# A change to a kernel

A Trainium2 kernel in Tile. Each change is traced through the code before it is run; then its result is given, and at the end why.

## The reference

~~~python
import numpy as np
def setup_inputs():
    batch, heads, seq, dim = 8, 8, 512, 64
    return {
        "q": np.random.randn(batch, heads, seq, dim).astype(np.float32),
        "k": np.random.randn(batch, heads, seq, dim).astype(np.float32),
    }
def reference(q: np.ndarray, k: np.ndarray) -> np.ndarray:
    scale = 1.0 / np.sqrt(q.shape[-1])
    return (np.einsum('bhqd,bhkd->bhqk', q, k) * scale).astype(np.float32)
import numpy as _np_drawn
_drawn = setup_inputs
def setup_inputs():
    _np_drawn.random.seed(56809997)
    return _drawn()
~~~

## The kernel

This version passes the check below.

~~~python
import concourse.bass as bass
import concourse.tile as tile
from concourse import bass_utils, mybir
def kernel_body(
    tc: tile.TileContext,
    q: bass.AP,
    k: bass.AP,
    out: bass.AP,
):
    nc = tc.nc
    B, H, S, D = q.shape
    scale = 1.0 / (D ** 0.5)
    P = 128
    UNITS = B // 2
    N = H
    M = P // (2 * H)
    R = S // M
    J = R // 2
    RO = 8
    U = S // RO
    JP = J // 2
    JJ = J // RO // 2
    W = 8
    IW = W // JJ
    TILES = N // 2
    CHUNKS = 4
    SLOTS = 12
    PAIRS = RO
    f32 = mybir.dt.float32
    bf16 = mybir.dt.bfloat16
    mult = mybir.AluOpType.mult
    names = ["ready", "room", "moved", "zeroed", "ident", "turn", "pe_act", "pe_dve",
             "free0", "free1", "free2", "out_act", "out_dve", "staged"]
    sem = {name: nc.alloc_semaphore(name) for name in names}
    load_sems = [nc.alloc_semaphore(f"load{n}") for n in range(2 * UNITS)]
    store_sems = [nc.alloc_semaphore(f"store{n}") for n in range(3)]
    q_r = q.rearrange("(v b) g (m j) d -> v (b g m) (j d)", b=2, j=R)
    k_r = k.rearrange("(v b) g (m j) d -> v (b g m) (j d)", b=2, j=R)
    out_r = out.rearrange("(v b) (t x h) (u i) k -> (v b t) (h u) x (i k)", b=2, x=2, h=2, i=RO)
    bigs = [nc.alloc_sbuf_tensor(f"big{n}", [P, 2, RO, S], f32)[:] for n in range(3)]
    xb = nc.alloc_sbuf_tensor("xb", [P, SLOTS * W, 2, D, 2], bf16)[:]
    xs = nc.alloc_sbuf_tensor("xs", [P, W, 2, D, 2], bf16)[:]
    kT = nc.alloc_sbuf_tensor("kT", [P, 2 * N, M, 2, J], bf16)[:]
    qz = nc.alloc_sbuf_tensor("qz", [P, 2 * N, RO, P], bf16)[:]
    identity = nc.alloc_sbuf_tensor("identity", [P, P], f32)[:]
    tp = nc.alloc_psum_tensor("tp", [P, W, P], f32)[:]
    pss = [nc.alloc_psum_tensor(f"ps{n}", [P, 2, S], f32)[:] for n in range(3)]
    def words(ap):
        return ap.bitcast(f32)
    def half(h):
        return slice(h * D, (h + 1) * D)
    kw = words(kT)
    qw = words(qz)
    xw = words(xb.rearrange("p w s d e -> p w (s d e)"))
    xsw = words(xs.rearrange("p w s d e -> p w (s d e)"))
    keys = kT.rearrange("p n m s j -> p n (m s j)")
    pe = nc.tensor
    def xf(v):
        return bigs[v % 3].rearrange("p x i k -> p (x i k)").rearrange(
            "p (x s c) -> p x s c", x=2, s=2)
    def load(v):
        for x, src in enumerate((k_r, q_r)):
            nc.sync.dma_start(out=xf(v)[:, x], in_=src[v].rearrange("p (s c) -> p s c", s=2)
                              ).then_inc(load_sems[2 * v + x], 16)
    with tc.tile_critical(no_gpsimd_drain=True):
        for v in range(UNITS - 1):
            load(v)
        pe.addr_align(bass.FETCH_BLOCK_INSTRUCTIONS, max_nops=0)
        for engine in (nc.scalar, nc.vector):
            engine.addr_align(bass.FETCH_BLOCK_INSTRUCTIONS // 2, max_nops=0)
    tc.close()
    tc.compile()
    nc.sync.wait_ge(sem["staged"], 1)
    load(UNITS - 1)
    def store_buffer(g):
        return bigs[(g + 1) % 3]
    for g in range(4 * UNITS):
        nc.sync.wait_ge(sem["out_act"], g + 1)
        nc.sync.sem_inc(sem["free0"], 1)
        nc.sync.wait_ge(sem["out_dve"], g + 1)
        nc.sync.sem_inc(sem["free1"], 1)
        nc.sync.dma_start(out=out_r[g], in_=store_buffer(g).rearrange("p x i k -> p x (i k)")
                          ).then_inc(store_sems[g % 3], 16)
    for n in range(3):
        nc.sync.wait_ge(store_sems[n], 16 * len(range(n, 4 * UNITS, 3)))
    nc.gpsimd.memset(identity, 0.0).then_inc(sem["ident"], 1)
    nc.gpsimd.wait_ge(sem["ident"], 1)
    nc.gpsimd.affine_select(out=identity, in_=identity, compare_op=mybir.AluOpType.not_equal,
                            fill=1.0, base=0, pattern=[[-1, P]], channel_multiplier=1
                            ).then_inc(sem["ident"], 1)
    def fill(c):
        if c > CHUNKS:
            nc.gpsimd.wait_ge(sem["turn"], c)
        w0 = c % SLOTS * W
        nc.gpsimd.tensor_copy(out=xs.rearrange("p w s d e -> p (w s d e)"),
                              in_=xb[:, w0:w0 + W].rearrange("p w s d e -> p (w s d e)")
                              ).then_inc(sem["ready"], 1)
    for v in range(UNITS):
        for x in range(2):
            w0 = (v * CHUNKS + 2 * x) % SLOTS * W
            nc.gpsimd.wait_ge(load_sems[2 * v + x], 16)
            if v == 3:
                nc.gpsimd.wait_ge(sem["turn"], CHUNKS)
            for s in range(2):
                src = xf(v)[:, x, s]
                dst = xb[:, w0:w0 + JP, s]
                if x == 0:
                    src = src.rearrange("p (j e d) -> p j e d", e=2, d=D)
                    dst = dst.rearrange("p j d e -> p j e d")
                else:
                    src = src.rearrange("p (j e i d) -> p j e i d", e=2, i=RO, d=D)
                    dst = dst.rearrange("p (i j) d e -> p j e i d", i=RO)
                cast = nc.gpsimd.tensor_copy(out=dst, in_=src)
                if s == 1 and v == 0:
                    cast.then_inc(sem["ready"], 2)
        nc.gpsimd.drain().then_inc(sem["staged" if v == 0 else "room"], 1)
        if v in (1, 2):
            fill(CHUNKS + v - 1)
    for g in range(2, CHUNKS * UNITS - 1):
        if g + CHUNKS < CHUNKS * UNITS:
            fill(g + CHUNKS)
        nc.gpsimd.wait_ge(store_sems[(g - 2) % 3], 16 * ((g - 2) // 3 + 1))
        nc.gpsimd.sem_inc(sem["room"], 1)
    def turn(src, dst):
        for w in range(W):
            ins = pe.transpose(out=dst[:, w], identity=identity, in_=src[:, w])
        ins.then_inc(sem["turn"], 1)
    def take(name, count=1):
        pe.wait_ge(sem[name], count).then_inc(sem[name], -count)
    def scores(n2, p):
        x, i = p // 4, p % 4 * 2
        take(f"free{p % 3}")
        ps = pss[p % 3]
        for w in range(2):
            ins = pe.matmul(out=ps[:, w, :],
                            lhsT=qz[:, bass.ds(n2 + x, 1), i + w].rearrange("p n c -> p (n c)"),
                            rhs=keys[:, bass.ds(n2 + x, 1)].rearrange("p n c -> p (n c)"),
                            start=True, stop=True)
        ins.then_inc(sem["pe_dve" if p % 2 else "pe_act"], 1)
    pe.wait_ge(sem["ident"], 2)
    first = [tp] + [ps.rearrange("p w (c k) -> p (w c) k", k=P) for ps in pss]
    for c in range(CHUNKS):
        take("ready")
        turn(xw[:, c * W:(c + 1) * W], first[c])
    pe.wait_ge(sem["moved"], 4 * CHUNKS).then_inc(sem["moved"], -3 * CHUNKS)
    for n in range(3):
        pe.sem_inc(sem[f"free{n}"], 1)
    with pe.Fori(0, CHUNKS * (UNITS - 1)) as g:
        take("moved", CHUNKS)
        take("room")
        n2 = g % (2 * TILES) * 2
        for p in range(3):
            scores(n2, p)
        take("ready")
        turn(xsw, tp)
        for p in range(3, PAIRS):
            scores(n2, p)
    take("moved", CHUNKS)
    with pe.Fori(CHUNKS * (UNITS - 1), CHUNKS * UNITS) as g:
        take("room")
        n2 = g % (2 * TILES) * 2
        for p in range(PAIRS):
            scores(n2, p)
    def move(copy, c, s, tile_):
        v, t = divmod(c, CHUNKS)
        n0 = v % 2 * N
        h0 = t % 2 * W
        if t < 2:
            src = tile_[half(s)].rearrange("d j (n h m) -> d h n m j", n=N, h=2)
        else:
            src = tile_[half(s)].rearrange("d (i jj) (n h m) -> d h i n m jj", jj=JJ, n=N, h=2)
            h0 = t % 2 * IW
        for h in range(2):
            if t < 2:
                dst = kw[half(h), n0:n0 + N, :, s, h0:h0 + W]
            else:
                dst = qw[half(h), n0:n0 + N, h0:h0 + IW, h * U // 2:(h + 1) * U // 2].rearrange(
                    "d n i (m s jj) -> d s i n m jj", s=2, jj=JJ)[:, s]
            copy(out=dst, in_=src[:, h]).then_inc(sem["moved"], 1)
    def evacuator(engine, copy, scaled, parity, done, drained):
        if parity:
            for v in range(2):
                engine.memset(qz[:, v * N:(v + 1) * N], 0.0).then_inc(sem["zeroed"], 1)
        for c in range(CHUNKS):
            engine.wait_ge(sem["turn"], c + 1)
            if c == 2:
                engine.wait_ge(sem["zeroed"], 2)
            move(copy, c, parity, first[c])
        count = 0
        for g in range(CHUNKS * UNITS):
            o = store_buffer(g)
            for p in range(parity, PAIRS, 2):
                x, i = p // 4, p % 4 * 2
                count += 1
                engine.wait_ge(done, count)
                scaled(o[:, x, i:i + 2, :], pss[p % 3]).then_inc(
                    sem[f"free{p % 3}"] if p < PAIRS - 2 else drained, 1)
                c = g + CHUNKS
                if p in (1, 2) and c < CHUNKS * UNITS:
                    engine.wait_ge(sem["turn"], c + 1)
                    move(copy, c, parity, tp)
    evacuator(nc.scalar, nc.scalar.copy,
              lambda o, ps: nc.scalar.mul(out=o, in_=ps, mul=scale),
              0, sem["pe_act"], sem["out_act"])
    evacuator(nc.vector, nc.vector.tensor_copy,
              lambda o, ps: nc.vector.tensor_scalar(out=o, in0=ps, scalar1=scale, scalar2=None,
                                                    op0=mult),
              1, sem["pe_dve"], sem["out_dve"])
_INS = ['q', 'k']
_OUTS = [((8, 8, 512, 512), 'float32')]
def kernel(**inputs):
    import numpy as _np
    import concourse.bacc as _bacc
    import concourse.tile as _tile
    from concourse import mybir as _mybir
    from concourse.bass_utils import run_bass_kernel_spmd as _run
    nc = _bacc.Bacc("TRN2", target_bir_lowering=False, num_devices=1)
    arrays, args = {}, []
    for name in _INS:
        a = _np.ascontiguousarray(inputs[name])
        if a.dtype.kind in "iu":
            a = a.astype(_np.int64)
        arrays[f"in_{name}_dram"] = a
        args.append(nc.dram_tensor(f"in_{name}_dram", a.shape, _mybir.dt.from_np(a.dtype), kind="ExternalInput").ap())
    for i, (shape, dtype) in enumerate(_OUTS):
        dt = _mybir.dt.from_np(_np.dtype(dtype))
        args.append(nc.dram_tensor(f"out_{i}_dram", shape, dt, kind="ExternalOutput").ap())
    with _tile.TileContext(nc) as tc:
        kernel_body(tc, *args)
    r = _run(nc, [arrays], core_ids=[0])
    got = tuple(r.results[0][f"out_{i}_dram"] for i in range(len(_OUTS)))
    return got[0]
~~~

## The check

Each version is built for the chip and then run in the instruction-level simulator with its race detector on. The run must end, and the outputs must be finite and agree with the reference within bounds. A version can fail by a data race, a semaphore race, a deadlock, NaN or inf, wrong values, a read of memory that it has not written, or a refusal by the build. The simulator fills memory that was never written with NaN and refuses most reads of bytes that still belong to an earlier tile. Tile gives a tile its slot at its first write; tiles of one tag take their slots in the order in which the code first writes them, while other ready work may be reordered; a deadlock over slots is found when the kernel is built.

## Change 1, to the kernel above

~~~diff
--- before.py
+++ after.py
@@ -30,7 +30,7 @@
     bf16 = mybir.dt.bfloat16
     mult = mybir.AluOpType.mult
     names = ["ready", "room", "moved", "zeroed", "ident", "turn", "pe_act", "pe_dve",
-             "free0", "free1", "free2", "out_act", "out_dve", "staged"]
+             "next", "free0", "free1", "free2", "out_act", "out_dve", "cast"]
     sem = {name: nc.alloc_semaphore(name) for name in names}
     load_sems = [nc.alloc_semaphore(f"load{n}") for n in range(2 * UNITS)]
     store_sems = [nc.alloc_semaphore(f"store{n}") for n in range(3)]
@@ -56,29 +56,26 @@
     keys = kT.rearrange("p n m s j -> p n (m s j)")
     pe = nc.tensor
     def xf(v):
-        return bigs[v % 3].rearrange("p x i k -> p (x i k)").rearrange(
+        return bigs[(0, 1, 2, 1)[v]].rearrange("p x i k -> p (x i k)").rearrange(
             "p (x s c) -> p x s c", x=2, s=2)
-    def load(v):
-        for x, src in enumerate((k_r, q_r)):
-            nc.sync.dma_start(out=xf(v)[:, x], in_=src[v].rearrange("p (s c) -> p s c", s=2)
-                              ).then_inc(load_sems[2 * v + x], 16)
+    def store_buffer(g):
+        return bigs[(0, 2, 1)[g % 3]]
+    def load(v, x):
+        nc.sync.dma_start(out=xf(v)[:, x],
+                          in_=(k_r, q_r)[x][v].rearrange("p (s c) -> p s c", s=2)
+                          ).then_inc(load_sems[2 * v + x], 16)
     with tc.tile_critical(no_gpsimd_drain=True):
         for v in range(UNITS - 1):
-            load(v)
-        pe.addr_align(bass.FETCH_BLOCK_INSTRUCTIONS, max_nops=0)
-        for engine in (nc.scalar, nc.vector):
-            engine.addr_align(bass.FETCH_BLOCK_INSTRUCTIONS // 2, max_nops=0)
+            for x in range(2):
+                load(v, x)
     tc.close()
     tc.compile()
-    nc.sync.wait_ge(sem["staged"], 1)
-    load(UNITS - 1)
-    def store_buffer(g):
-        return bigs[(g + 1) % 3]
-    for g in range(4 * UNITS):
+    for x in range(2):
+        nc.sync.wait_ge(sem["cast"], x + 1)
+        load(UNITS - 1, x)
+    for g in range(CHUNKS * UNITS):
         nc.sync.wait_ge(sem["out_act"], g + 1)
-        nc.sync.sem_inc(sem["free0"], 1)
-        nc.sync.wait_ge(sem["out_dve"], g + 1)
-        nc.sync.sem_inc(sem["free1"], 1)
+        nc.sync.wait_ge(sem["out_dve"], g + 1).then_inc(sem["next"], 1)
         nc.sync.dma_start(out=out_r[g], in_=store_buffer(g).rearrange("p x i k -> p x (i k)")
                           ).then_inc(store_sems[g % 3], 16)
     for n in range(3):
@@ -88,39 +85,48 @@
     nc.gpsimd.affine_select(out=identity, in_=identity, compare_op=mybir.AluOpType.not_equal,
                             fill=1.0, base=0, pattern=[[-1, P]], channel_multiplier=1
                             ).then_inc(sem["ident"], 1)
-    def fill(c):
-        if c > CHUNKS:
-            nc.gpsimd.wait_ge(sem["turn"], c)
+    def fill(copy, c):
         w0 = c % SLOTS * W
-        nc.gpsimd.tensor_copy(out=xs.rearrange("p w s d e -> p (w s d e)"),
-                              in_=xb[:, w0:w0 + W].rearrange("p w s d e -> p (w s d e)")
-                              ).then_inc(sem["ready"], 1)
+        copy(out=xs.rearrange("p w s d e -> p (w s d e)"),
+             in_=xb[:, w0:w0 + W].rearrange("p w s d e -> p (w s d e)")).then_inc(sem["ready"], 1)
+    def cast(v, x, s, j0, j1, dst):
+        src = xf(v)[:, x, s]
+        if x == 0:
+            src = src.rearrange("p (j e d) -> p j e d", e=2, d=D)[:, j0:j1]
+            dst = dst[:, :, s].rearrange("p j d e -> p j e d")
+        else:
+            src = src.rearrange("p (j e i d) -> p j e i d", e=2, i=RO, d=D)
+            dst = dst[:, :, s].rearrange("p (i j) d e -> p j e i d", i=RO)
+        return nc.gpsimd.tensor_copy(out=dst, in_=src)
     for v in range(UNITS):
         for x in range(2):
             w0 = (v * CHUNKS + 2 * x) % SLOTS * W
             nc.gpsimd.wait_ge(load_sems[2 * v + x], 16)
-            if v == 3:
+            if v == UNITS - 1 and x == 0:
                 nc.gpsimd.wait_ge(sem["turn"], CHUNKS)
-            for s in range(2):
-                src = xf(v)[:, x, s]
-                dst = xb[:, w0:w0 + JP, s]
-                if x == 0:
-                    src = src.rearrange("p (j e d) -> p j e d", e=2, d=D)
-                    dst = dst.rearrange("p j d e -> p j e d")
-                else:
-                    src = src.rearrange("p (j e i d) -> p j e i d", e=2, i=RO, d=D)
-                    dst = dst.rearrange("p (i j) d e -> p j e i d", i=RO)
-                cast = nc.gpsimd.tensor_copy(out=dst, in_=src)
-                if s == 1 and v == 0:
-                    cast.then_inc(sem["ready"], 2)
-        nc.gpsimd.drain().then_inc(sem["staged" if v == 0 else "room"], 1)
-        if v in (1, 2):
-            fill(CHUNKS + v - 1)
+            if v == 1 and x == 0:
+                cast(v, x, 0, 0, W, xs)
+                cast(v, x, 0, W, JP, xb[:, w0 + W:w0 + JP])
+                cast(v, x, 1, W, JP, xb[:, w0 + W:w0 + JP])
+                last = cast(v, x, 1, 0, W, xs)
+                last.then_inc(sem["ready"], 1)
+            else:
+                for s in range(2):
+                    last = cast(v, x, s, 0, JP, xb[:, w0:w0 + JP])
+                if v == 0:
+                    last.then_inc(sem["ready"], 2)
+            if v != 1 and x == 1:
+                nc.gpsimd.drain().then_inc(sem["room"], 1)
+            elif v == 1 and x == 0:
+                nc.gpsimd.drain().then_inc(sem["cast"], 1)
+            elif v == 1 and x == 1:
+                last.then_inc(sem["cast"], 1)
     for g in range(2, CHUNKS * UNITS - 1):
         if g + CHUNKS < CHUNKS * UNITS:
-            fill(g + CHUNKS)
-        nc.gpsimd.wait_ge(store_sems[(g - 2) % 3], 16 * ((g - 2) // 3 + 1))
-        nc.gpsimd.sem_inc(sem["room"], 1)
+            nc.gpsimd.wait_ge(sem["turn"], g + CHUNKS)
+            fill(nc.gpsimd.tensor_copy, g + CHUNKS)
+        nc.gpsimd.wait_ge(store_sems[(g - 2) % 3], 16 * ((g - 2) // 3 + 1)
+                          ).then_inc(sem["room"], 1)
     def turn(src, dst):
         for w in range(W):
             ins = pe.transpose(out=dst[:, w], identity=identity, in_=src[:, w])
@@ -129,9 +135,12 @@
         pe.wait_ge(sem[name], count).then_inc(sem[name], -count)
     def scores(n2, p):
         x, i = p // 4, p % 4 * 2
-        take(f"free{p % 3}")
+        if p != 1:
+            take(f"free{p % 3}" if p else "next")
         ps = pss[p % 3]
         for w in range(2):
+            if p == 0 and w == 1:
+                take("room")
             ins = pe.matmul(out=ps[:, w, :],
                             lhsT=qz[:, bass.ds(n2 + x, 1), i + w].rearrange("p n c -> p (n c)"),
                             rhs=keys[:, bass.ds(n2 + x, 1)].rearrange("p n c -> p (n c)"),
@@ -142,25 +151,20 @@
     for c in range(CHUNKS):
         take("ready")
         turn(xw[:, c * W:(c + 1) * W], first[c])
-    pe.wait_ge(sem["moved"], 4 * CHUNKS).then_inc(sem["moved"], -3 * CHUNKS)
-    for n in range(3):
-        pe.sem_inc(sem[f"free{n}"], 1)
-    with pe.Fori(0, CHUNKS * (UNITS - 1)) as g:
-        take("moved", CHUNKS)
-        take("room")
+    take("moved", 4 * CHUNKS)
+    for name in ("next", "free2"):
+        pe.sem_inc(sem[name], 1)
+    with pe.Fori(0, CHUNKS * UNITS) as g:
         n2 = g % (2 * TILES) * 2
         for p in range(3):
             scores(n2, p)
-        take("ready")
-        turn(xsw, tp)
+        with pe.If(g < CHUNKS * (UNITS - 1)):
+            take("ready")
+            turn(xsw, tp)
         for p in range(3, PAIRS):
             scores(n2, p)
-    take("moved", CHUNKS)
-    with pe.Fori(CHUNKS * (UNITS - 1), CHUNKS * UNITS) as g:
-        take("room")
-        n2 = g % (2 * TILES) * 2
-        for p in range(PAIRS):
-            scores(n2, p)
+        with pe.If(g < CHUNKS * (UNITS - 1)):
+            take("moved", CHUNKS)
     def move(copy, c, s, tile_):
         v, t = divmod(c, CHUNKS)
         n0 = v % 2 * N
@@ -199,6 +203,8 @@
                 if p in (1, 2) and c < CHUNKS * UNITS:
                     engine.wait_ge(sem["turn"], c + 1)
                     move(copy, c, parity, tp)
+            if g == 0 and not parity:
+                fill(copy, CHUNKS + 1)
     evacuator(nc.scalar, nc.scalar.copy,
               lambda o, ps: nc.scalar.mul(out=o, in_=ps, mul=scale),
               0, sem["pe_act"], sem["out_act"])
~~~

### Trace

1. The diff, hunk by hunk.
   - Names: `staged` goes; `next` and `cast` arrive (15 semaphores).
   - `xf`: unit 3 lands in big1 instead of big0. `store_buffer`: big0, big2, big1 instead of big1, big2, big0. `load` takes (v, x). The `addr_align` calls go.
   - Sync: the unit-3 loads wait on `cast`; the `free0`/`free1` increments become one `next`.
   - GpSimd: `fill` loses its internal wait; `cast` becomes a function; v=1, x=0 casts partly into `xs`; drains and increments are rearranged.
   - PE: p=0 takes `next`, and `room` between its two matmuls; p=1 takes nothing; the two loops become one with `pe.If`; `moved` is taken at the trip's end.
   - ScalarE does `fill(copy, 5)` after g=0.

2. Constants: UNITS=4, CHUNKS=4, JP=16, W=8, SLOTS=12, PAIRS=8. No tensor grows.

3. Big buffers. Loads: v0→big0, v1→big1, v2→big2, v3→big1. Stores: g=0→big0, g=1→big2, g=2→big1, g=3→big0. The `room` increments come at the v=0 drain, the v=2 drain, the v=3 drain, then 13 from g=2..14, totalling 16 for 16 takes. The first frees big0 after its only casts, the second big2 after v2's, the third big1 after v3's. The fourth waits `store_sems[0]` ≥ 16, which is store 0 out of big0, and serves g=3. For the last, g=14 waits `store_sems[0]` ≥ 80, store 12, and g=15 writes big0. Every room matches its buffer.

4. Could unit 3's load overwrite big1 while v1 casts still read it? `load(3, 0)` waits `cast` ≥ 1, set by the drain after the four x=0 casts. `load(3, 1)` waits `cast` ≥ 2, set by `last.then_inc(sem["cast"], 1)` on the s=1 copy only. The s=0 copy precedes it with no drain. The Trainium skill gives each Q7 core a strict FIFO and says an instruction completes when all eight cores are done; each core has thus finished s=0 before its share of s=1. Closed.

5. The new cast shapes. `xf(1)[:, 0, s]` is [128, 2048], viewed as j16 e2 d64; `[:, 0:8]` gives [128, 8, 2, 64]. `xs[:, :, s]` is [128, 8, 64, 2], permuted to [128, 8, 2, 64]. `xb[:, 40:48]` has the same shape. For x=1 the unchanged 16-wide form splits as i8 j2. Shapes agree, all on SBUF.

6. Who supplies each chunk? Chunks 0–3 come from xb 0..31, v0. Chunk 4 is written straight into `xs`, both s values, and its old slot 32..39 is left unwritten. Does anything read that slot? Fills use c=5 (40..47), 6, 7 (48..63), 8..11 (64..95) and 12..15 (0..31); none touches 32..39. Chunk 5's slot is written by the two middle casts before `last`.

7. `ready`: v0 gives 2+2, taken by four startup turns. The fifth comes from v1's `last`, for trip g=0. The sixth comes from ScalarE. The seventh is GpSimd's, behind `wait_ge(sem["turn"], 6)`, so it cannot meet trip 1's wait. No two increments from different engines can satisfy one wait out of order.

8. ScalarE's fill is the newest access. It reads xb 40..47 and writes `xs`. In g=0 ScalarE waited `turn` ≥ 5 at p=2, which follows PE's read of chunk 4 from `xs`, which follows the `ready` of v1's final x=0 cast. That orders both the read of xb and the overwrite of `xs`. GpSimd's next write of `xs` waits `turn` ≥ 6, after PE has read chunk 5. ScalarE may read and write SBUF bf16, and a Copy preserves the values. Closed.

9. GpSimd reading its own xb writes: v1 x=1 has no drain of its own, but chunks 6 and 7 are read only after the v2 and v3 drains, each core staying on its own partitions. v3 overwrites xb 0..31 behind `turn` ≥ 4 at x=0; x=1 follows in order.

10. PSUM credits per trip. Takes: p0 `next`, p2 `free2`, p3 `free0`, p4 `free1`, p5 `free2`, p6 `free0`, p7 `free1`. Increments: p0 and p3 `free0`, p1 and p4 `free1`, p2 and p5 `free2`, then `next` from sync after both `out_act` and `out_dve`. Is p=1 unguarded? Its bank pair ps1 was last read by VectorE at p=7, which increments `out_dve`; `next` waits for that, and p=0 took `next` earlier on PE. First trip: the initial `next`=1 and `free2`=1 follow `take("moved", 16)`, which covers the evacuation of the startup transposes. `free0` for p3 can come only from ScalarE's p0, for p6 only from VectorE's p3.

11. `room` between the p=0 matmuls: w=0 only writes ps0. `pe_act` rises on w=1, after `room`, so ScalarE touches the store buffer afterwards; VectorE's p=1 follows too.

12. `moved`: 16 at startup, then 4 per trip for g=0..11, 64 in all, against 16×4 increments. Trip 3 ends by taking chunk 7, so unit 1 is complete before g=4. Trip 11 takes chunk 15. tp is rewritten only after the previous trip's take. Trips 12..15 skip both `If` bodies, and the evacuators stop at c=16 likewise.

13. Cycles? At a trip's end PE waits for moves that need only `turn`, already issued, and matmuls already issued. `next` needs out_act/out_dve of the same trip, with all matmuls issued. Sync's wait on `cast` needs only loads 0 and 1. GpSimd's v3 needs sync's load and the startup turns. No cycle.

14. `pe.If(g < 12)` inside `pe.Fori`: static operands inside, and `n2 + 1` is first used at p=4 outside the body, so no value is defined in a skipped branch. The printed lines do not show the builder's treatment of an engine `If` after compile; the language has conditions of this form. `wait_ge(...).then_inc` with a positive count follows the form `take` uses.

15. No fault was found. The riskiest new access is ScalarE's fill of `xs` from GpSimd's xb, closed by `engine.wait_ge(sem["turn"], c + 1)` at p=2. The remaining doubt is the `If` construct. The forecast is a pass.

Verdict before the run: it passes the check (chance of passing: 84 in 100).

### Result

The version passed the check. It also gave the right result on a Trainium2 chip.

## Why change 1 passed

A near version failed with a semaphore race:

~~~text
SemaphoreRace: Pool (I-194) increments semaphore 101:room from 0 to 1 and is not ordered after PE (I-288)'s wait for it >= 1, which can be met by Pool (I-191) (incremented it to 1) and also by this update: on hardware the wait may pass after either.
~~~

From that version to this one:

~~~diff
--- before.py
+++ after.py
@@ -116,5 +116,5 @@
                 if v == 0:
                     last.then_inc(sem["ready"], 2)
-            if v == 0 and x == 1:
+            if v != 1 and x == 1:
                 nc.gpsimd.drain().then_inc(sem["room"], 1)
             elif v == 1 and x == 0:
@@ -122,6 +122,4 @@
             elif v == 1 and x == 1:
                 last.then_inc(sem["cast"], 1)
-            elif v > 1 and x == 1:
-                last.then_inc(sem["room"], 1)
     for g in range(2, CHUNKS * UNITS - 1):
         if g + CHUNKS < CHUNKS * UNITS:
~~~

Three early `room` increments each promise that the casts have finished with a big buffer, and later ones come from `nc.gpsimd.wait_ge(store_sems[(g - 2) % 3], ...).then_inc(sem["room"], 1)`. PE takes them by count, so order alone gives them meaning. The third one guards big1, which unit 3's casts read and trip 2's evacuations overwrite. The line that keeps it right is `nc.gpsimd.drain().then_inc(sem["room"], 1)` under `v != 1 and x == 1`: the Trainium skill's PSUM page says a drain waits until the engine is idle, while a sequencer-only instruction does not wait for earlier engine work to complete.

The near version put units 2 and 3's increments on `last.then_inc(sem["room"], 1)`, at the cast's completion. The message says that I-194's increment is not ordered after PE's wait that I-191 can also meet. The ids give no source lines, but their spacing fits: after unit 3's `last`, the loop issues a `turn` wait, a `fill` copy, then the `store_sems` wait with its increment. Likely these are I-191 and I-194. That wait could count first, letting trip 2 write big1 under the cast. The drain forces the order. The deciding rule comes from the message, with the page explaining it; the hazard on a chip is not run.

The trace in hindsight. The forecast was right, but no step tests the point on which the near version broke. Step 3 matches each `room` increment to its buffer ("Every room matches its buffer") by assuming their order; it never asks whether a sequencer wait's increment could overtake a cast's. Recounted, its numbers hold: 3 drains plus 13 for g=2..14 make 16, and 80 is store 12. The counts of steps 7, 10 and 12 also hold. Step 14 rested on the builder's treatment of `pe.If`, which the printed lines do not show; the result settles that it builds and runs, in the simulator and on the chip.

To carry over. When a counted semaphore is raised both by a Pool compute instruction's completion and by a later sequencer wait on the same queue, check that a drain or a wait orders the first increment before the second.
